# A change to a kernel

A Trainium2 kernel in raw Bass. Each change is traced through the code before it is run; then its result is given, and at the end why.

## The inputs

From the reference program:

~~~python
D_MODEL = 2048
BATCH = 1
SEQ = 256
DEPTH = 1
A_HEADS = 16
A_HEAD_DIM = 128
A_PATTERNS = ((128, 1), (512, 4), (2048, 16))
A_BLOCK = 128
A_WIDTH = A_HEADS * A_HEAD_DIM
B_HEADS = 16
Q_LORA = 512
KV_LORA = 512
QK_NOPE = 128
QK_ROPE = 64
V_HEAD = 128
ROPE_THETA = 10000.0
Q_BLOCK = 128
N_KEYS = 128
N_EXPERTS = N_KEYS * N_KEYS
PEER_HEADS = 8
PEER_QDIM = 256
PEER_TOPK = 16
PEER_CHUNK = 128
LN_EPS = 1e-5
RMS_EPS = 1e-6
ALPHA = (2.0 * DEPTH) ** 0.25
BETA = (8.0 * DEPTH) ** -0.25
NEG = -1e30
IN_SIZES = (A_WIDTH, A_WIDTH, A_WIDTH, Q_LORA, KV_LORA, QK_ROPE, 2 * D_MODEL)
IN_WIDTH = sum(IN_SIZES)
IN_SPLITS = tuple(int(v) for v in np.cumsum(IN_SIZES)[:-1])
kernel_name = 'hybrid_dilated_mla_peer_deepnorm'
~~~

The reference program's inputs, by name, type and shape:

~~~text
x: float32 [1, 256, 2048]
w_in: float32 [1, 2048, 11328]
b_gates: float32 [1, 4096]
a_w_out: float32 [1, 2048, 2048]
mla_q_norm: float32 [1, 512]
mla_w_uq: float32 [1, 512, 3072]
mla_kv_norm: float32 [1, 512]
mla_w_ukv: float32 [1, 512, 4096]
mla_w_out: float32 [1, 2048, 2048]
w_out: float32 [1, 2048, 2048]
ln1_g: float32 [1, 2048]
ln1_b: float32 [1, 2048]
peer_w_query: float32 [1, 2048, 2048]
peer_sub_keys_1: float32 [1, 128, 128]
peer_sub_keys_2: float32 [1, 128, 128]
peer_expert_down: float32 [1, 16384, 2048]
peer_expert_up: float32 [1, 16384, 2048]
ln2_g: float32 [1, 2048]
ln2_b: float32 [1, 2048]
~~~

## The kernel

This version passes the check below. Parts that the changes do not touch are left out, as marked.

~~~python
import math
from contextlib import ExitStack
import numpy as np
import concourse.bass as bass
from concourse import mybir
F32 = mybir.dt.float32
F32R = mybir.dt.float32r
U32 = mybir.dt.uint32
ALU = mybir.AluOpType
ACT = mybir.ActivationFunctionType
AX_X = mybir.AxisListType.X
P = 128
T = 256
TT = T // P
D = 2048
KD = D // P
HEADS = 16
LORA = 512
KL = LORA // P
ROPE = 64
NOPE = 128
NKEYS = 128
PEER_HEADS = 8
TOPK = 16
# ... lines 25 to 38 left out
T_WQ = T_WO + KD
T_DN = T_WQ + KD
T_UP = T_DN + NKEYS
N_TILES = T_UP + NKEYS
HALF = 1024
WIDE = 384
UNITS = PEER_HEADS * TT
BLANKS = NKEYS // 4
ROUTED = 16
DENSE = T - ROUTED
ROUTED_AT = P - ROUTED
GROUPS = P // ROUTED
COLUMNS = SLOTS // GROUPS
# ... lines 52 to 63 stand in the diff
C_ONE = C_ID + P
C_IOTA = C_ONE + P
C_SLOPE = C_IOTA + TOPK
C_TOKEN = C_SLOPE + HEADS
N_CONST = C_TOKEN + 16
S_BG, S_QN, S_KN, S_G1, S_B1 = 0, 2 * KD, 2 * KD + KL, 2 * KD + 2 * KL, 3 * KD + 2 * KL
N_SMALL = 4 * KD + 2 * KL + 8
class Tile:
    def __init__(self, const, i=0, step=0):
        self.const, self.i, self.step = const, i, step
        self.par = const % 2
        self.n = i * step + const if step else const
        self.pair = i * (step // 2) + const // 2 if step else const // 2
    def next(self):
        return Tile(self.const + 1, self.i, self.step)
    def half(self, hf):
        return self.n * 2 + hf
    def slot(self, hf):
        return 2 * self.par + hf
class Chain:
    def __init__(self, eng, sem):
        self.eng, self.sem, self.base, self.k = eng, sem, 0, 0
    def link(self, ins):
        ins.then_inc(self.sem, 1)
        self.k += 1
        self.eng.wait_ge(self.sem, self.base + self.k)
# ... lines 90 to 96 left out
def build(nc, stream, x_t, const_in, small_in, keys_t, ln2, rows_dram, y_out, a_dram, g_dram):
    ctx = ExitStack()
    def sb(name, shape, dt=F32, stack=ctx):
        return stack.enter_context(nc.sbuf_tensor(name, shape, dt))
    def sem(name):
        return ctx.enter_context(nc.semaphore(name))
    raw = sb("raw", [P, 4, HALF])
    w_first = sb("w_first", [P, 2, 2, HALF], F32R)
    sb("gap_w", [P, 32])
    w_second = sb("w_second", [P, 2, 2, HALF], F32R)
    w_hi = [(w_first, w_second)[s % 2][:, 0, s // 2, :] for s in range(4)]
    w_lo = [(w_first, w_second)[s % 2][:, 1, s // 2, :] for s in range(4)]
    small = sb("small", [P, N_SMALL])
# ... lines 110 to 117 stand in the diff
    mix_mem = ExitStack()
    b_hi = sb("b_hi", [P, KD, T], F32R, mix_mem)
    b_lo = sb("b_lo", [P, KD, T], F32R, mix_mem)
    gate_a = sb("gate_a", [P, KD, T], F32, mix_mem)
    gate_b = sb("gate_b", [P, KD, T], F32, mix_mem)
    lat = sb("lat", [P, 2 * KL, T], F32, mix_mem)
# ... lines 124 to 138 left out
    down_mem = ExitStack()
    qp = sb("qp", [P, KD, T], F32, down_mem)
    keys = sb("keys", [P, 2, NKEYS], F32, down_mem)
# ... lines 142 to 149 left out
    sc = sb("sc", [P, TT, 2 * PEER_HEADS, NKEYS], F32, down_mem)
    act4 = sb("act4", [P, 2, 4, T], F32, down_mem)
    work = sb("work", [P, TOPK * TOPK], F32, down_mem)
    cand = sb("cand", [P, TOPK * TOPK], F32, down_mem)
    pick = sb("pick", [P, 2, TOPK, TOPK], F32, down_mem)
    val = sb("val", [P, 3, TOPK], F32, down_mem)
    idx = sb("idx", [P, 3, TOPK], U32, down_mem)
    idx2 = sb("idx2", [P, 2, TOPK], U32, down_mem)
    idx_f = sb("idx_f", [P, 4, TOPK], F32, down_mem)
    slot = sb("slot", [P, 2, TOPK], F32, down_mem)
# ... lines 160 to 165 stand in the diff
    up_mem = ExitStack()
    a_in = sb("a_in", [P, 2, 4, T], F32, up_mem)
    g_in = sb("g_in", [P, 2, 4, T], F32, up_mem)
    m_f = sb("m_f", [P, 2, T], F32, up_mem)
    m_hi = sb("m_hi", [P, 2, T], F32R, up_mem)
    m_lo = sb("m_lo", [P, 2, T], F32R, up_mem)
# ... lines 172 to 179 left out
    ps = ctx.enter_context(nc.psum_tensor("ps", [P, 8 * 512], F32))
    acc = [ps[:, 0:1024], ps[:, 1024:2048]]
# ... lines 182 to 186 left out
    raw_in = [sem(f"raw_in{s}") for s in range(4)]
    hi_ready, lo_ready, half_used = sem("hi_ready"), sem("lo_ready"), sem("half_used")
    acc_free = [sem("acc_free0"), sem("acc_free1")]
    x_in, par_in, keys_in, ln2_in = [sem(f"x_in{q}") for q in range(4)], sem("par_in"), sem("keys_in"), sem("ln2_in")
    par_in2 = sem("par_in2")
    x_hi, x_lo, vt_ready, vt_mm, v_ready = sem("x_hi"), sem("x_lo"), sem("vt_ready"), sem("vt_mm"), sem("v_ready")
    eps_ok, sum_ready, u_ready = sem("eps_ok"), sem("sum_ready"), sem("u_ready")
    ev_q, ev_v = sem("ev_q"), sem("ev_v")
    s_ready, max_ready, p_ready, pn_ready = sem("s_ready"), sem("max_ready"), sem("p_ready"), sem("pn_ready")
    pt_ready, pts_ready, o_ready, o_hi, o_lo = sem("pt_ready"), sem("pts_ready"), sem("o_ready"), sem("o_hi"), sem("o_lo")
    sq_ready, ms_ready, var_ready, std_ready = sem("sq_ready"), sem("ms_ready"), sem("var_ready"), sem("std_ready")
    cn_ready, c_hi_r, c_lo_r, kr_ready, rope_q = sem("cn_ready"), sem("c_hi_r"), sem("c_lo_r"), sem("kr_ready"), sem("rope_q")
    mix_f, mix_hi, mix_lo = sem("mix_f"), sem("mix_hi"), sem("mix_lo")
    r_hi_r, r_lo_r, cols_hi, cols_lo = sem("r_hi_r"), sem("r_lo_r"), sem("cols_hi"), sem("cols_lo")
    csum_ready, gain_ready, q_ready, q_scaled, q_done = (
        sem("csum_ready"), sem("gain_ready"), sem("q_ready"), sem("q_scaled"), sem("q_done"))
    r_ready, mean_ready, cen_ready, csq_ready, cvar_ready = sem("r_ready"), sem("mean_ready"), sem("cen_ready"), sem("csq_ready"), sem("cvar_ready")
    h1_ready, h1_hi, h1_lo = sem("h1_ready"), sem("h1_hi"), sem("h1_lo")
    sc_mm, sc_ready, ht_mm, ht_ready = sem("sc_mm"), sem("sc_ready"), sem("ht_mm"), sem("ht_ready")
    a_out = [sem("a_out0"), sem("a_out1")]
    top_ready, gexp_ready, slots_ready = sem("top_ready"), sem("gexp_ready"), sem("slots_ready")
# ... lines 208 to 221 stand in the diff
    def list_col(k, h):
        return k % GROUPS, 2 * h + k // GROUPS
    r_sq = h1_n.rearrange("p t (q n) -> p (t q) n", q=2)
    q_s, k_s, qr_s = head[:, 0, :], head[:, 1, :], head[:, 3, :]
    v_s = head[:, 2, :].rearrange("p (b n) -> p b n", b=TT)
    g_view = g_dram.rearrange("(n j) p t -> n p j t", j=4)
# ... lines 228 to 243 left out
    def _(sp):
        def x_part(q):
            sp.dma_start(res[:, 4 * q:4 * q + 4, :], x_t[:, 4 * q:4 * q + 4, :]).then_inc(x_in[q], 16)
# ... lines 247 to 268 left out
    def _(pool):
        pool.wait_ge(x_in[3], 16)
        pool.dma_start(small[:], small_in).then_inc(par_in, 16)
# ... lines 272 to 282 left out
        for k in range(KD):
            pool.wait_ge(h1_lo, k + 1)
            ins = pool.tensor_scalar(res[:, k, :], res[:, k, :], small[:, S_B1 + k:S_B1 + k + 1], None, ALU.add)
            ins.then_inc(h1_ready, 1)
        pool.wait_ge(h1_lo, KD)
        pool.dma_start(ln2_s[:], ln2.partition_broadcast(P)).then_inc(ln2_in, 16)
        def loads(i, b):
            pool.dma_start(a_in[:, b], a_dram[i * 2 + b]).then_inc(ag_in[b], 16)
# ... lines 291 to 298 left out
        def scatter(tt, h, k):
            n = ROUTED_AT if tt else P
            j, c = list_col(k, h)
            pool.indirect_dma_start(out=g_cell, out_offset=bass.IndirectOffsetOnAxis(ap=lists[0:n, tt, 1, j, c:c + 1], axis=0),
                                    in_=lists[0:n, tt, 2, j, c:c + 1].bitcast(F32), in_offset=None,
                                    compute_op=ALU.add).then_inc(g_put[tt], 16)
# ... lines 305 to 309 left out
        def put_pair(c):
# ... lines 311 to 314 left out
            for c in (c, c + 1):
                pool.indirect_dma_start(out=g_cell, out_offset=bass.IndirectOffsetOnAxis(ap=routed[:, 1, c:c + 1], axis=0),
                                        in_=val_b[:, c:c + 1], in_offset=None, compute_op=ALU.add).then_inc(b_put, 16)
# ... lines 318 to 340 left out
        for b in range(2):
            pool.wait_ge(a_out[b], 32)
            loads(0, b)
        with pool.Fori(1, NKEYS // 8) as i:
            for b in range(2):
                pool.wait_ge(m_ready, i * 8 + (4 * b + 4))
                pool.wait_ge(a_out[b], i * 16 + 32)
                loads(i, b)
    @block.scalar
    def _(act):
        for b in range(2):
            act.sem_inc(acc_free[b], 1)
            act.sem_inc(a_out[b], 16)
        def hi(t, halves=(0, 1), moved=False):
            for hf in halves:
                act.wait_ge(raw_in[t.slot(hf)], t.pair * 16 + 16)
                act.wait_ge(half_used, t.half(hf) + 1)
                act.activation(weights(t, hf, moved)[0], raw[:, t.slot(hf), :], ACT.Copy).then_inc(hi_ready, 1)
        def done(t):
            act.wait_ge(half_used, t.half(1) + 1 + HALVES_FREE)
        def exps(a, with_sum):
# ... lines 362 to 365 left out
            act.activation(logit[:, 128:384], logit[:, 128:384], ACT.Exp, bias=stat[:, 1:2], **z).then_inc(p_ready, 1)
        def pt_copy(a):
            act.wait_ge(pt_ready, a + 1)
            act.activation(p_t[:], ps_p[:, 0:384], ACT.Copy).then_inc(pts_ready, 1)
        def out_hi(a, dst):
            act.wait_ge(o_ready, a + 1)
            act.activation(dst, ps_o[:, 0:T], ACT.Copy).then_inc(o_hi, 1)
        for q in range(4):
            act.wait_ge(x_in[q], 16)
            act.activation(a_hi[:, 4 * q:4 * q + 4, :], res[:, 4 * q:4 * q + 4, :], ACT.Copy).then_inc(x_hi, 1)
            if q in (0, 2):
                hi(Tile(0), (q // 2,))
        def v_copy(a):
            act.wait_ge(vt_mm, a + 1)
            act.activation(v_s, ps_m[:, 0:T].rearrange("p (b n) -> p b n", b=TT), ACT.Copy).then_inc(v_ready, 1)
        def head_a(h, first):
# ... lines 382 to 384 left out
            act.activation(q_s, acc[t.par][:, 0:T], ACT.Copy).then_inc(acc_free[t.par], 1)
# ... lines 386 to 390 left out
            act.activation(k_s, acc[t.par][:, 0:T], ACT.Copy).then_inc(acc_free[t.par], 1)
# ... lines 392 to 396 left out
            act.activation(v_t[:], acc[t.par][:, 0:T], ACT.Copy).then_inc(acc_free[t.par], 1)
# ... lines 398 to 403 left out
            act.activation(gate_a[:, h, :], acc[t.par][:, 0:T], ACT.Identity, bias=small[:, one(h)]).then_inc(acc_free[t.par], 1)
# ... lines 405 to 408 left out
        def squares(c):
            t = Tile(T_LAT + KL * c + KL - 1)
            act.wait_ge(acc_free[t.par], t.pair + 2)
# ... lines 412 to 416 left out
        def norm_hi(c):
            act.wait_ge(cn_ready, c + 1)
            act.activation(c_hi[:, KL * c:KL * c + KL, :], lat[:, KL * c:KL * c + KL, :], ACT.Copy).then_inc(c_hi_r, 1)
        for m in range(2 * KL):
            t = Tile(T_LAT + m)
            hi(t.next())
# ... lines 423 to 427 left out
            act.activation(lat[:, m, :], acc[t.par][:, 0:T], ACT.Copy).then_inc(acc_free[t.par], 1)
# ... lines 429 to 432 left out
        hi(Tile(T_LAT + 2 * KL + 1))
        norm_hi(0)
        hi(Tile(T_LAT + 2 * KL + 2))
        norm_root(1)
        def gates(i, b, first):
            t = Tile(T_GB + b, i, 2) if not first else Tile(T_GB + 2 * i + b)
            if not first or i or b:
                hi(t.next())
# ... lines 441 to 444 left out
            act.activation(gate_b[:, one(i * 2 + b), :], acc[t.par][:, 0:T].rearrange("p (o t) -> p o t", o=1), ACT.Sigmoid,
                           bias=small[:, one(i * 2 + (KD + b))]).then_inc(acc_free[t.par], 1)
# ... lines 447 to 452 left out
        def head_b(h, first, a):
            t = Tile(T_MLA, h, 2) if not first else Tile(T_MLA)
            hi(t.next())
# ... lines 456 to 458 left out
            A = acc[t.par]
            act.activation(q_s, A[:, 0:T], ACT.Copy).then_inc(ev_q, 1)
            act.activation(k_s, A[:, 512:512 + T], ACT.Copy)
            act.activation(v_t[:], A[:, 768:1024], ACT.Copy).then_inc(ev_v, 1)
            t = t.next()
            hi(t.next())
            if not first:
                out_hi(a - 1, a_hi[:, h - 1, :])
# ... lines 467 to 471 left out
        def mix(i, b, first):
            t = Tile(T_MO + b, i, 2) if not first else Tile(T_MO + b)
            hi(t.next())
            if first and b == 0:
                pt_copy(2 * HEADS - 1)
                out_hi(2 * HEADS - 1, a_hi[:, HEADS - 1, :])
            act.wait_ge(mix_f, i * 2 + (b + 1))
            act.activation(b_hi[:, i * 2 + b, :], lat[:, b, :], ACT.Copy).then_inc(mix_hi, 1)
# ... lines 480 to 486 left out
        act.activation(r_hi[:, :, T:T + 1], small[:, S_G1:S_G1 + KD].rearrange("p (k o) -> p k o", o=1), ACT.Copy)
        act.activation(r_hi[:, :, T + 1:T + 2], small[:, S_B1:S_B1 + KD].rearrange("p (k o) -> p k o", o=1), ACT.Copy).then_inc(cols_hi, 1)
        with act.Fori(0, KD // 2) as i:
            for b in range(2):
                t = Tile(T_WO + b, i, 2)
                hi(t.next())
                act.wait_ge(acc_free[t.par], t.pair + 2)
                act.activation(r_hi[:, one(i * 2 + b), 0:T], res[:, one(i * 2 + b), :], ACT.Copy,
                               scale=small[:, one(i * 2 + (S_G1 + b))]).then_inc(r_hi_r, 1)
        def square(q):
            act.wait_ge(cen_ready, q + 1)
            act.activation(r_sq[:, q, :].rearrange("p (a t) -> p a t", a=4), res[:, 4 * q:4 * q + 4, :], ACT.Square).then_inc(csq_ready, 1)
        def gains(b):
            t = Tile(T_WQ + b)
            done(t)
# ... lines 502 to 508 stand in the diff
        for b in range(KD):
            hi(Tile(T_WQ + b).next())
            if b == 0:
                square(0)
                square(1)
# ... lines 514 to 523 left out
        for k in h1_part(KD - 1):
            h1_high(k)
        for b in (KD - 1, KD):
            for j in q_part(b):
                q_shift(j)
        for g in range(8):
# ... lines 530 to 570 stand in the diff
                if last and b == 7:
                    break
                hi(t.next(), moved=not first or b > 0)
                n = i * 8 + b if not last else NKEYS - 8 + b
                m_high(n + 1, (b + 1) % 2)
        up_tiles(0, False, True)
        with act.Fori(1, NKEYS // 8 - 1) as i:
# ... lines 578 to 581 left out
        for tt in range(TT):
            act.wait_ge(nmean_ready, tt + 1)
            for c in range(4):
                act.activation(junk[:, c, :], y_s[:, tt, 512 * c:512 * c + 512], ACT.Square, bias=moment[:, tt, 0:1],
                               accum_out=squares_s[:, tt, c:c + 1]).then_inc(act_step, 1)
            act.wait_ge(act_step, 5 * tt + 4)
            act.activation(junk[:, 0, 0:4], squares_s[:, tt, :], ACT.Identity, accum_out=moment[:, tt, 1:2]).then_inc(act_step, 1)
            act.wait_ge(act_step, 5 * tt + 5)
            act.activation(moment[:, tt, 2:3], moment[:, tt, 1:2], ACT.Sqrt, bias=stat[:, 14:15], scale=1.0 / D).then_inc(sd_ready, 1)
    @block.vector
    def _(dve):
        ch = Chain(dve, dve_step)
        link = ch.link
        dve.sem_inc(lo_ready, HALVES_FREE)
        dve.sem_inc(o_lo, 1)
        dve.sem_inc(m_ready, 8)
        def lo(t, halves=(0, 1), moved=False):
            for hf in halves:
                s = t.slot(hf)
                dve.wait_ge(hi_ready, t.half(hf) + 1)
                high, low = weights(t, hf, moved)
                dve.tensor_tensor(low, raw[:, s, :], high.bitcast(F32), ALU.subtract).then_inc(lo_ready, 1)
        def done(t):
            dve.wait_ge(half_used, t.half(1) + 1 + HALVES_FREE)
        def softmax(a, dilated, h):
            dve.wait_ge(s_ready, a + 1)
            if dilated:
                link(dve.scalar_tensor_tensor(out=logit[:], in0=col(C_D, 384), scalar=cst[:, bass.ds(h + C_SLOPE, 1)],
                                              in1=col(C_NA, 384), op0=ALU.mult, op1=ALU.add))
                link(dve.scalar_tensor_tensor(out=logit[:], in0=ps_s[:, 0:384], scalar=SCALE_A, in1=logit[:],
                                              op0=ALU.mult, op1=ALU.add))
            else:
                link(dve.scalar_tensor_tensor(out=logit[:], in0=ps_s[:, 0:384], scalar=SCALE_B, in1=col(C_NB, 384),
                                              op0=ALU.mult, op1=ALU.add))
# ... lines 616 to 626 left out
        def out_lo(a, dst, hi_part):
            dve.wait_ge(o_hi, a + 1)
            dve.tensor_tensor(dst, ps_o[:, 0:T], hi_part, ALU.subtract).then_inc(o_lo, 1)
        dve.memset(stat[:, 14:15], LN_EPS).then_inc(eps_ok, 1)
        for q in range(4):
            dve.wait_ge(x_hi, q + 1)
            dve.tensor_tensor(a_lo[:, 4 * q:4 * q + 4, :], res[:, 4 * q:4 * q + 4, :], a_hi[:, 4 * q:4 * q + 4, :].bitcast(F32),
                              ALU.subtract).then_inc(x_lo, 1)
            if q in (0, 2):
                lo(Tile(0), (q // 2,))
        def head_a(h, first):
            t = Tile(T_QKVG, h, 4) if not first else Tile(0)
            lo(t.next())
            t = t.next()
            lo(t.next())
            t = t.next()
            lo(t.next())
# ... lines 644 to 646 left out
            lo(t.next())
# ... lines 648 to 656 left out
        def rotary(t, src, dst, signal, copied=None):
# ... lines 658 to 663 left out
            dve.tensor_tensor(rot[:, 1, :], src[ROPE:P], col(C_ROPE, T)[ROPE:P], ALU.mult).then_inc(acc_free[t.par], 1)
            dve.wait_ge(acc_free[t.par], t.pair + 2)
            dve.tensor_tensor(dst, rot[:, 0, :], rot[:, 1, :], ALU.add).then_inc(signal, 1)
        def norm_var(c):
            dve.wait_ge(ms_ready, c + 1)
            dve.tensor_scalar(rstd[c][:], (ps_m, ps_s)[c][:, 0:T], 1.0 / LORA, RMS_EPS, ALU.mult, ALU.add).then_inc(var_ready, 1)
# ... lines 670 to 678 left out
        def norm_lo(c):
            dve.wait_ge(c_hi_r, c + 1)
            s = slice(KL * c, KL * c + KL)
            dve.tensor_tensor(c_lo[:, s, :], lat[:, s, :], c_hi[:, s, :].bitcast(F32), ALU.subtract).then_inc(c_lo_r, 1)
# ... lines 683 to 697 left out
        rotary(t, acc[t.par][:, 0:T], kr_s[0:ROPE, :], kr_ready)
        lo(Tile(T_GB + 2))
        norm_inverse(1)
        lo(Tile(T_GB + 3))
        norm_apply(1)
        lo(Tile(T_GB + 4))
        norm_lo(1)
        with dve.Fori(2, KD // 2) as i:
            for b in range(2):
                lo(Tile(T_GB + b, i, 2).next())
        def head_b(h, first, a):
            t = Tile(T_MLA, h, 2) if not first else Tile(T_MLA)
            lo(t.next())
            rotary(t, acc[t.par][:, T:2 * T], qr_s[0:ROPE, :], rope_q, a - (HEADS - 1))
            t = t.next()
            lo(t.next())
            done(t)
            dve.tensor_tensor(gate_a[:, h, :], acc[t.par][:, 0:T], gate_a[:, h, :], ALU.mult).then_inc(acc_free[t.par], 1)
            if not first:
                out_lo(a - 1, a_lo[:, h - 1, :], a_hi[:, h - 1, :].bitcast(F32))
# ... lines 718 to 723 left out
        def mix(i, b, first):
            t = Tile(T_MO + b, i, 2) if not first else Tile(T_MO + b)
            lo(t.next())
            if first and b == 0:
                out_lo(2 * HEADS - 1, a_lo[:, HEADS - 1, :], a_hi[:, HEADS - 1, :].bitcast(F32))
            done(t)
            dve.tensor_tensor(gate_b[:, i * 2 + b, :], acc[t.par][:, 0:T], gate_b[:, i * 2 + b, :],
                              ALU.mult).then_inc(acc_free[t.par], 1)
            dve.wait_ge(acc_free[t.par], t.pair + 2)
            dve.tensor_tensor(lat[:, b, :], gate_b[:, i * 2 + b, :], gate_a[:, i * 2 + b, :], ALU.add).then_inc(mix_f, 1)
            dve.wait_ge(mix_hi, i * 2 + (b + 1))
            dve.tensor_tensor(b_lo[:, i * 2 + b, :], lat[:, b, :], b_hi[:, i * 2 + b, :].bitcast(F32),
                              ALU.subtract).then_inc(mix_lo, 1)
# ... lines 737 to 743 left out
        for c, at in enumerate((S_G1, S_B1)):
            ins = dve.tensor_tensor(r_lo[:, :, T + c:T + c + 1], small[:, at:at + KD].rearrange("p (k o) -> p k o", o=1),
                                    r_hi[:, :, T + c:T + c + 1].bitcast(F32), ALU.subtract)
        ins.then_inc(cols_lo, 1)
        with dve.Fori(0, KD // 2) as i:
            for b in range(2):
                t = Tile(T_WO + b, i, 2)
                lo(t.next())
                done(t)
                dve.scalar_tensor_tensor(out=res[:, i * 2 + b, :], in0=res[:, i * 2 + b, :], scalar=ALPHA, in1=acc[t.par][:, 0:T],
                                         op0=ALU.mult, op1=ALU.add).then_inc(acc_free[t.par], 1)
                dve.wait_ge(acc_free[t.par], t.pair + 2)
                dve.tensor_tensor(run[:, b, :], run[:, b, :], res[:, i * 2 + b, :], ALU.add).then_inc(sum_ready, 1)
                dve.wait_ge(r_hi_r, i * 2 + (b + 1))
                dve.scalar_tensor_tensor(out=r_lo[:, one(i * 2 + b), 0:T], in0=res[:, one(i * 2 + b), :],
                                         scalar=small[:, one(i * 2 + (S_G1 + b))], in1=r_hi[:, one(i * 2 + b), 0:T].bitcast(F32),
                                         op0=ALU.mult, op1=ALU.subtract).then_inc(r_lo_r, 1)
        def center(q):
            s = slice(4 * q, 4 * q + 4)
            dve.tensor_tensor(res[:, s, :], res[:, s, :], n_mean[:].rearrange("p (a t) -> p a t", a=1).to_broadcast([P, 4, T]),
                              ALU.add).then_inc(cen_ready, 1)
        def add_squares(q):
            dve.wait_ge(csq_ready, q + 1)
            link(dve.tensor_tensor(r_sq[:, 0, :], r_sq[:, 0, :], r_sq[:, q, :], ALU.add))
        def less_mean(b):
            t = Tile(T_WQ + b)
            dve.wait_ge(gain_ready, b + 1)
            dve.scalar_tensor_tensor(out=qp[:, b, :], in0=n_mean[:], scalar=gain[:, b, 0:1], in1=acc[t.par][:, 0:T],
                                     op0=ALU.mult, op1=ALU.add).then_inc(q_ready, 1)
            dve.sem_inc(acc_free[t.par], 1)
        def q_scale(j):
            dve.wait_ge(q_ready, j + 1)
            dve.tensor_tensor(qp[:, j, :], qp[:, j, :], n_rstd[:], ALU.mult).then_inc(q_scaled, 1)
        def h1_scale(k):
            dve.scalar_tensor_tensor(out=res[:, k, :], in0=res[:, k, :], scalar=small[:, S_G1 + k:S_G1 + k + 1],
                                     in1=n_rstd[:], op0=ALU.mult, op1=ALU.mult).then_inc(u_ready, 1)
# ... lines 780 to 787 stand in the diff
                dve.wait_ge(mean_ready, 1)
                link(dve.tensor_scalar(n_mean[:], ps_m[:, 0:T], -1.0 / D, None, ALU.mult))
                center(0)
                center(1)
            if b in (1, 2):
# ... lines 793 to 797 left out
            if b == 4:
                add_squares(3)
                dve.sem_inc(csum_ready, 1)
            if b == 6:
                dve.wait_ge(mean_ready, 2)
                dve.tensor_scalar(n_rstd[:], ps_s[:, 0:T], 1.0 / D, LN_EPS, ALU.mult, ALU.add).then_inc(cvar_ready, 1)
# ... lines 804 to 809 left out
                q_scale(j)
            less_mean(b)
            for k in h1_part(b - 1):
                h1_low(k)
        for j in q_part(KD):
# ... lines 815 to 821 stand in the diff
        def cols(v):
            return v.rearrange("p (o b) -> p o b", o=1).to_broadcast([P, TOPK, TOPK])
        def first8(lists):
            own_wait()
            for v, ix, src, rest in lists:
                ins = dve.max(out=v[:, 0:8], in_=src)
            link(ins)
            own_wait()
            for v, ix, src, rest in lists:
                dve.max_index(out=ix[:, 0:8], in_max=v[:, 0:8], in_values=src)
                ins = dve.match_replace(out=rest, in_to_replace=v[:, 0:8], in_values=src, imm_value=-3e38)
            link(ins)
        def next8(lists):
            own_wait()
            for v, ix, src, rest in lists:
                ins = dve.max(out=v[:, 8:16], in_=rest)
            link(ins)
        def next8_at(lists):
            own_wait()
            for v, ix, src, rest in lists:
                ins = dve.max_index(out=ix[:, 8:16], in_max=v[:, 8:16], in_values=rest)
            link(ins)
        def own_wait():
            dve.memset(carrier[:, 0:1], 0.0)
        both_halves = [(val[:, s, :], idx[:, s, :], cand[:, NKEYS * s:NKEYS * s + NKEYS], work[:, NKEYS * s:NKEYS * s + NKEYS])
                       for s in range(2)]
        pairs = [(val[:, 2, :], idx[:, 2, :], cand[:], work[:])]
        def key_lists(h, tt):
            link(dve.tensor_copy(cand[:].rearrange("p (s n) -> p s n", s=2), sc[:, tt, 2 * h:2 * h + 2, :]))
        def pair_list():
            link(dve.tensor_tensor(cand[:].rearrange("p (a b) -> p a b", b=TOPK), rows(val[:, 0, :]), cols(val[:, 1, :]), ALU.add))
        def top_score():
            dve.tensor_scalar(stat[:, 4:5], val[:, 2, 0:1], -1.0, None, ALU.mult).then_inc(top_ready, 1)
        four = [P, 2, TOPK, TOPK]
        def expert_picks():
            dve.tensor_scalar(idx2[:, 0, :], idx[:, 2, :], 4, None, ALU.logical_shift_right)
            link(dve.tensor_scalar(idx2[:, 1, :], idx[:, 2, :], 15, None, ALU.bitwise_and))
            dve.tensor_copy(idx_f[:, 0:2, :], idx[:, 0:2, :])
            link(dve.tensor_copy(idx_f[:, 2:4, :], idx2[:]))
            link(dve.tensor_tensor(pick[:], idx_f[:, 2:4, :].rearrange("p s (a o) -> p s a o", o=1).to_broadcast(four),
                                   iota[:, 0:TOPK].rearrange("p (s o b) -> p s o b", s=1, o=1).to_broadcast(four), ALU.is_equal))
        def by_group(v):
            return v.rearrange("p (f j) -> p f j", f=TOPK // GROUPS)
        def top_experts(u, h, tt):
            def to(n):
                return lists[:, tt, n, :, 2 * h:2 * h + 2].rearrange("p j f -> p f j")
            link(dve.tensor_tensor(pick[:], pick[:], idx_f[:, 0:2, :].rearrange("p s (o b) -> p s o b", o=1).to_broadcast(four),
                                   ALU.mult))
            link(dve.tensor_reduce(slot[:], pick[:], AX_X, ALU.add))
            if tt:
                dve.scalar_tensor_tensor(out=to(0), in0=by_group(slot[:, 0, :]), scalar=float(NKEYS), in1=by_group(slot[:, 1, :]),
                                         op0=ALU.mult, op1=ALU.add)
            link(dve.tensor_scalar(slot[:, 0, :], slot[:, 0, :], float(T), col(C_TOKEN + tt, 1), ALU.mult, ALU.add))
            dve.wait_ge(gexp_ready, u + 1)
            link(dve.reciprocal(stat[:, 15:16], stat[:, 5:6]))
            dve.scalar_tensor_tensor(out=to(1), in0=by_group(slot[:, 1, :]), scalar=float(T * NKEYS), in1=by_group(slot[:, 0, :]),
                                     op0=ALU.mult, op1=ALU.add)
            dve.tensor_scalar(to(2).bitcast(F32), by_group(val[:, 2, :]), stat[:, 15:16], None, ALU.mult).then_inc(slots_ready, 1)
            dve.wait_ge(slots_ready, u + 1)
        def dot(d):
            if d == 0:
                dve.wait_ge(rows_in, 16 * GROUPS)
            dve.wait_ge(row_in[d % ROW_BUFS], 16 * (d // ROW_BUFS) + 16)
            dve.scalar_tensor_tensor(out=row_buf[d % ROW_BUFS], in0=row_buf[d % ROW_BUFS], scalar=1.0, in1=h_rows[:], op0=ALU.mult, op1=ALU.mult,
                                     accum_out=u_b[:, d:d + 1]).then_inc(dot_ready, 1)
        def gated(half):
# ... lines 888 to 921 stand in the diff
                top_experts(u, h, tt)
            if n in DOT_TILES:
# ... lines 924 to 931 stand in the diff
                              ALU.mult).then_inc(m_ready, 1)
# ... lines 933 to 941 stand in the diff
                if last and b == 7:
                    break
                lo(t.next(), moved=not first or b > 0)
                n = i * 8 + b if not last else NKEYS - 8 + b
                dve.wait_ge(half_used, t.half(0) + HALVES_FREE)
                rnd = i if not last else NKEYS // 8 - 1
                m_mult(n + 1, (rnd + (1 if b < 7 else 2)) * 32, (b + 1) % 8)
                m_low(n + 1, (b + 1) % 2)
        up_tiles(0, False, True)
        with dve.Fori(1, NKEYS // 8 - 1) as i:
            up_tiles(i, False)
        up_tiles(0, True)
        def residual(tt, c):
            o = slice(512 * c, 512 * c + 512)
            dve.wait_ge(y_ready, 4 * tt + c + 1)
            return dve.scalar_tensor_tensor(out=y_s[:, tt, o], in0=h1_n[:, tt, o], scalar=ALPHA,
                                            in1=ps[:, D * tt + 512 * c:D * tt + 512 * c + 512], op0=ALU.mult, op1=ALU.add,
                                            accum_out=sums[:, tt, c:c + 1])
        def mean(tt, ins):
            link(ins)
            link(dve.tensor_reduce(moment[:, tt, 1:2], sums[:, tt, :], AX_X, ALU.add, negate=True))
            link(dve.tensor_scalar(moment[:, tt, 0:1], moment[:, tt, 1:2], 1.0 / D, None, ALU.mult))
            dve.sem_inc(nmean_ready, 1)
        def times_g(tt, c):
            o = slice(512 * c, 512 * c + 512)
            return dve.scalar_tensor_tensor(out=u_s[:, tt, o], in0=y_s[:, tt, o], scalar=moment[:, tt, 0:1], in1=ln2_s[:, 0, o],
                                            op0=ALU.add, op1=ALU.mult)
# ... lines 969 to 972 left out
        def plus_b(tt, c):
            o = slice(512 * c, 512 * c + 512)
            dve.scalar_tensor_tensor(out=u_s[:, tt, o], in0=u_s[:, tt, o], scalar=moment[:, tt, 3:4], in1=ln2_s[:, 1, o],
                                     op0=ALU.mult, op1=ALU.add).then_inc(out_ready, 1)
# ... lines 977 to 984 left out
        ins = times_g(0, 3)
# ... lines 986 to 998 left out
    def _(pe):
        pe.sem_inc(half_used, HALVES_FREE)
        def half_ready(t, hf):
            pe.wait_ge(lo_ready, t.half(hf) + 1 + HALVES_FREE)
        def three(out, w_slot, c0, cn, act_h, act_l, first, last):
            wh, wl = w_hi[w_slot][:, c0:c0 + cn], w_lo[w_slot][:, c0:c0 + cn]
            for q, (w, a) in enumerate(((wh, act_h), (wh, act_l), (wl, act_h))):
                ins = pe.matmul(out, w, a, start=first and q == 0, stop=last and q == 2)
            return ins
        def full(t, ah, al, before=None, n=T):
            pe.wait_ge(acc_free[t.par], t.pair + 1)
            for hf in range(2):
                half_ready(t, hf)
                for k in range(KD // 2):
                    kk = hf * (KD // 2) + k
                    if before is not None and kk in before:
                        before[kk]()
                    ins = three(acc[t.par][:, 0:n], t.slot(hf), P * k, P, ah[:, kk, 0:n], al[:, kk, 0:n], kk == 0, kk == KD - 1)
                ins.then_inc(half_used, 1)
        def up_proj(t):
            A = acc[t.par]
            pe.wait_ge(acc_free[t.par], t.pair + 1)
            half_ready(t, 0)
            for m in range(2):
                for k in range(KL):
                    ins = three(A[:, T * m:T * m + T], t.slot(0), LORA * m + P * k, P, c_hi[:, k, :], c_lo[:, k, :], k == 0, k == KL - 1)
            ins.then_inc(half_used, 1)
# ... lines 1026 to 1030 left out
            ins.then_inc(half_used, 1)
# ... lines 1032 to 1052 left out
        def quarters(sem):
            return {4 * q: lambda q=q: pe.wait_ge(sem, q + 1) for q in range(4)}
        def head_a(h, first):
# ... lines 1056 to 1066 left out
            pe.wait_ge(acc_free[0], u.pair + 2)
            pe.wait_ge(acc_free[1], u.pair + 2)
# ... lines 1069 to 1072 left out
            pe.wait_ge(acc_free[u.par], u.pair + 2)
# ... lines 1074 to 1084 left out
        for m in range(2 * KL + 1):
            full(Tile(T_LAT + m), a_hi, a_lo)
# ... lines 1087 to 1092 left out
        with pe.Fori(0, KD // 2) as i:
            for b in range(2):
                full(Tile(T_GB + b, i, 2), a_hi, a_lo)
# ... lines 1096 to 1099 left out
        def head_b(h, first, a):
# ... lines 1101 to 1105 left out
            full(t, b_hi, b_lo)
# ... lines 1107 to 1116 left out
        full(Tile(T_MO), a_hi, a_lo, {
# ... lines 1118 to 1120 left out
        full(Tile(T_MO + 1), a_hi, a_lo)
        with pe.Fori(1, KD // 2) as i:
            for b in range(2):
                full(Tile(T_MO + b, i, 2), a_hi, a_lo)
        pe.wait_ge(mix_lo, KD - 1)
        full(Tile(T_WO), b_hi, b_lo, {15: lambda: pe.wait_ge(mix_lo, KD)})
        full(Tile(T_WO + 1), b_hi, b_lo)
        with pe.Fori(1, KD // 2) as i:
            for b in range(2):
                full(Tile(T_WO + b, i, 2), b_hi, b_lo)
# ... lines 1131 to 1145 left out
        for b in range(KD):
            hooks = {k: lambda k=k: r_block(k) for k in range(KD)} if b == 0 else {8: square_sum} if b == 5 else None
            full(Tile(T_WQ + b), r_hi, r_lo, hooks, T + 2)
        pe.wait_ge(keys_in, 16)
        for g in range(8):
            tt, c0 = g % 2, 4 * (g // 2)
            pe.wait_ge(q_done, c0 + 4)
            if g >= 4:
                pe.wait_ge(sc_ready, g - 3)
# ... lines 1155 to 1157 left out
            ins.then_inc(sc_mm, 1)
        for g in range(8):
            tt, c0 = g % 2, 4 * (g // 2)
            pe.wait_ge(sc_ready, g + 5) if g < 4 else pe.wait_ge(ht_ready, g - 3)
            pe.wait_ge(h1_ready, c0 + 4)
            for c in range(4):
# ... lines 1164 to 1172 stand in the diff
            pe.wait_ge(mlo_ready, n + 1)
            for hf in range(2):
                half_ready(t, hf)
                high, low = weights(t, hf, moved)
                for tt in range(TT):
                    s = slice(P * tt, P * tt + P)
                    for q, (m, w) in enumerate(((m_hi, high), (m_hi, low), (m_lo, high))):
                        for c in range(2):
                            o = D * tt + HALF * hf + 512 * c
                            ins = pe.matmul(ps[:, o:o + 512], m[:, b % 2, s], w[:, 512 * c:512 * c + 512],
                                            start=first and q == 0, stop=False, skip_group_check=True)
                ins.then_inc(half_used, 1)
        def up_bank(t, b, tt, c):
# ... lines 1186 to 1188 left out
            high, low = weights(t, c // 2, True)
            pe.matmul(ps[:, o:o + 512], m_hi[:, b % 2, s], high[:, w], start=False, stop=False, skip_group_check=True)
            pe.matmul(ps[:, o:o + 512], m_hi[:, b % 2, s], low[:, w], start=False, stop=False, skip_group_check=True)
            return pe.matmul(ps[:, o:o + 512], m_lo[:, b % 2, s], high[:, w], start=False, stop=False, skip_group_check=True)
        for b in range(8):
            up(Tile(T_UP + b), b, b, b > 1, b == 0)
        with pe.Fori(1, NKEYS // 8 - 1) as i:
            for b in range(8):
                up(Tile(T_UP + b, i, 8), i * 8 + b, b)
        for b in range(6):
            up(Tile(T_UP + NKEYS - 8 + b), NKEYS - 8 + b, b)
        last = (Tile(N_TILES - 2), Tile(N_TILES - 1))
        for b, t in enumerate(last):
            pe.wait_ge(mlo_ready, NKEYS - 1 + b)
            for c in range(4):
                if c % 2 == 0:
                    half_ready(t, c // 2)
# ... lines 1206 to 1242 left out
def _stream(w_in, a_w_out, mla_w_uq, mla_w_ukv, mla_w_out, w_out, w_query, down, up):
# ... lines 1244 to 1254 left out
    dn = down.reshape(NKEYS, NKEYS, KD, P).transpose(1, 3, 2, 0).reshape(NKEYS, P, D)
# ... lines 1256 to 1278 left out
    args.append(nc.dram_tensor("a_dram", (NKEYS // 4, P, 4, T), F32).ap())
# ... lines 1280 to 1283 left out
~~~

## The check

Each version is built for the chip and then run in the instruction-level simulator with its race detector on. The run must end, and the outputs must be finite and agree with the reference within bounds. A version can fail by a data race, a semaphore race, a deadlock, NaN or inf, wrong values, a read of memory that it has not written, or a refusal by the build. The simulator fills memory that was never written with NaN and refuses most reads of bytes that still belong to an earlier tile.

## Change 1, to the kernel above

~~~diff
--- before.py
+++ after.py
@@ -52,12 +52,12 @@
 ROW_BUFS = 4
 FIRST_UNITS = [(1, h) for h in range(5)]
 LATER_UNITS = [(1, 5), (0, 0), (1, 6), (0, 1), (1, 7)] + [(0, h) for h in range(2, 8)]
-FETCH_AT = [34, 45, 56, 63, 71, 78, 85, 89, 93, 96, 101, 105]
-PAIR_AT = [112, 120, 128, 136, 144, 152, 160, 168]
-DOT_TILES = [46, 51, 56, 61, 66, 71] + list(range(75, 95, 2))
-GELU_TILES = [79, 87, 95]
+FETCH_AT = [48, 64, 77, 86, 96, 104, 109, 112, 117, 121, 124, 128]
+PAIR_AT = [134, 139, 144, 149, 155, 160, 165, 170]
+DOT_TILES = [52, 58, 64, 70, 76, 82] + list(range(85, 105, 2))
+GELU_TILES = [89, 97, 105]
 GELU_COLS = [slice(0, 8), slice(8, 12), slice(12, 16)]
-UNIT_AT = [4 * u if u < 8 else 32 + 5 * (u - 8) for u in range(UNITS)] + [72]
+UNIT_AT = [0] + [5 * u - 4 if u < 8 else 36 + 6 * (u - 8) for u in range(1, UNITS)] + [84]
 C_D, C_NA, C_NB, C_C = 0, 384, 768, 1152
 C_ROPE = 1536
 C_ID = C_ROPE + T
@@ -110,8 +110,8 @@
     stat = sb("stat", [P, 16])
     carrier = sb("carrier", [P, 16])
     sb("gap_a", [P, 96])
-    a_hi = sb("a_hi", [P, KD, T], F32R)
-    a_lo = sb("a_lo", [P, KD, T], F32R)
+    a_all = sb("a_all", [P, KD, 2 * T], F32R)
+    a_hi, a_lo = a_all[:, :, 0:T], a_all[:, :, T:2 * T]
     res = sb("res", [P, KD, T])
     cst = sb("cst", [P, N_CONST])
     sb("gap_b", [P, 80])
@@ -160,6 +160,7 @@
     lists = sb("lists", [P, TT, 3, GROUPS, COLUMNS], U32, down_mem)
     routed = sb("routed", [P, 3, COLUMNS], U32, down_mem)
     h_rows = sb("h_rows", [P, D], F32, down_mem)
+    part = sb("part", [P, 2, DENSE], F32, down_mem)
     u_b = sb("u_b", [P, COLUMNS], F32, down_mem)
     val_b = sb("val_b", [P, COLUMNS], F32, down_mem)
     down_mem.close()
@@ -208,14 +209,16 @@
     blank_ready, g_zero, g_put = sem("blank_ready"), sem("g_zero"), [sem("g_put0"), sem("g_put1")]
     pad_ready = sem("pad_ready")
     ones_ready, rows_in, routed_in, row_in = sem("ones_ready"), sem("rows_in"), sem("routed_in"), [sem(f"row_in{b}") for b in range(ROW_BUFS)]
+    part_ready, sum_done, gelu_done = sem("part_ready"), sem("sum_done"), sem("gelu_done")
     dot_ready, ub_gelu, vb_ready, b_put = sem("dot_ready"), sem("ub_gelu"), sem("vb_ready"), sem("b_put")
     ag_in = [sem("ag_in0"), sem("ag_in1")]
     m_ready, mhi_ready, mlo_ready, y_ready = sem("m_ready"), sem("mhi_ready"), sem("mlo_ready"), sem("y_ready")
     nmean_ready, sd_ready, out_ready, y_done = (
         sem("nmean_ready"), sem("sd_ready"), sem("out_ready"), sem("y_done"))
     dve_step, act_step = sem("dve_step"), sem("act_step")
-    up_hi = a_hi.rearrange("p k t -> p (k t)")[:, 16:16 + 2 * HALF].rearrange("p (s n) -> p s n", s=2)
-    up_lo = a_lo.rearrange("p k t -> p (k t)")[:, 16:16 + 2 * HALF].rearrange("p (s n) -> p s n", s=2)
+    a_flat = a_all.rearrange("p k t -> p (k t)")
+    up_hi = a_flat[:, 16:16 + 2 * HALF].rearrange("p (s n) -> p s n", s=2)
+    up_lo = a_flat[:, KD * T + 16:KD * T + 16 + 2 * HALF].rearrange("p (s n) -> p s n", s=2)
     def weights(t, hf, moved=False):
         return (up_hi[:, t.par, :], up_lo[:, t.par, :]) if moved and hf else (w_hi[t.slot(hf)], w_lo[t.slot(hf)])
     row_buf = [m.rearrange("p k t -> p (k t)")[:, D * b:D * b + D] for m in (qp, res) for b in range(2)]
@@ -502,7 +505,8 @@
             act.activation(gain[:, b, :], acc[t.par][:, T:T + 2], ACT.Copy).then_inc(gain_ready, 1)
         def h1_high(k):
             act.wait_ge(u_ready, k + 1)
-            act.activation(a_hi[:, k, :], res[:, k, :], ACT.Identity, bias=small[:, S_B1 + k:S_B1 + k + 1]).then_inc(h1_hi, 1)
+            act.activation(a_all[:, k, 0:DENSE], res[:, k, 0:DENSE], ACT.Identity,
+                           bias=small[:, S_B1 + k:S_B1 + k + 1]).then_inc(h1_hi, 1)
         def q_shift(j):
             act.wait_ge(q_scaled, j + 1)
             act.activation(qp[:, j, :], qp[:, j, :], ACT.Identity, bias=gain[:, j, 1:2]).then_inc(q_done, 1)
@@ -530,41 +534,47 @@
             act.wait_ge(sc_mm, g + 1)
             act.activation(sc[:, g % 2, 4 * (g // 2):4 * (g // 2) + 4, :], spare[g % 4].rearrange("p (a n) -> p a n", a=4),
                            ACT.Copy).then_inc(sc_ready, 1)
+        hi(Tile(T_DN + 1))
         for g in range(8):
             act.wait_ge(ht_mm, g + 1)
             act.activation(h1_n[:, g % 2, 512 * (g // 2):512 * (g // 2) + 512], spare[g % 4], ACT.Copy).then_inc(ht_ready, 1)
         def m_high(n, par):
             act.wait_ge(m_ready, n + 1 + 8)
             act.activation(m_hi[:, par, :], m_f[:, par, :], ACT.Copy).then_inc(mhi_ready, 1)
-        def gelu(t, b, rnd):
+        def copy_low(n):
+            t = Tile(T_DN + n)
             done(t)
-            if b % 4 == 0:
-                act.wait_ge(a_out[b // 4], rnd * 16 + 16)
-            act.activation(act4[:, b // 4, b % 4, 0:DENSE], acc[t.par][:, 0:DENSE], ACT.Gelu).then_inc(acc_free[t.par], 1)
-            if b % 4 == 3:
-                act.wait_ge(acc_free[t.par], t.pair + 2)
-                act.dma_start(a_dram[rnd * 2 + b // 4], act4[:, b // 4, :, :]).then_inc(a_out[b // 4], 16)
+            act.activation(part[:, t.par, :], acc[t.par][:, DENSE:2 * DENSE], ACT.Copy).then_inc(part_ready, 1)
+        def gelu(n):
+            b = n // 4 % 2
+            act.wait_ge(sum_done, n + 1)
+            if n % 4 == 0:
+                act.wait_ge(a_out[b], n // 8 * 16 + 16)
+            act.activation(act4[:, b, n % 4, 0:DENSE], part[:, Tile(T_DN + n).par, :], ACT.Gelu).then_inc(gelu_done, 1)
+            if n % 4 == 3:
+                act.wait_ge(gelu_done, n + 1)
+                act.dma_start(a_dram[n // 4], act4[:, b, :, :]).then_inc(a_out[b], 16)
         def top_exp(u):
             act.wait_ge(top_ready, u + 1)
             act.activation(val[:, 2, :], val[:, 2, :], ACT.Exp, bias=stat[:, 4:5], accum_out=stat[:, 5:6]).then_inc(gexp_ready, 1)
         act.wait_ge(ones_ready, 1)
-        for n in range(NKEYS - 8):
+        top_exp(0)
+        for n in range(NKEYS):
             t = Tile(T_DN + n)
-            hi(t.next())
-            if n + 1 in UNIT_AT[1:]:
+            if n:
+                hi(t.next())
+                gelu(n - 1)
+            if n + 1 in UNIT_AT[2:]:
                 top_exp(UNIT_AT.index(n + 1) - 1)
             if n in GELU_TILES:
                 half = GELU_TILES.index(n)
                 c = GELU_COLS[half]
                 act.wait_ge(dot_ready, c.stop)
                 act.activation(val_b[:, c], u_b[:, c], ACT.Gelu).then_inc(ub_gelu, 1)
-            gelu(t, n % 8, n // 8)
-        for b in range(8):
-            t = Tile(T_DN + NKEYS - 8 + b)
-            hi(t.next())
-            if b == 7:
+            if n == NKEYS - 1:
                 m_high(0, 0)
-            gelu(t, b, NKEYS // 8 - 1)
+            copy_low(n)
+        gelu(NKEYS - 1)
         def up_tiles(i, last, first=False):
             for b in range(8):
                 t = Tile(T_UP + b, i, 8) if not last else Tile(T_UP + NKEYS - 8 + b)
@@ -780,8 +790,8 @@
         def h1_low(k):
             dve.wait_ge(u_ready, k + 1)
             dve.wait_ge(h1_hi, k + 1)
-            dve.scalar_tensor_tensor(out=a_lo[:, k, :], in0=res[:, k, :], scalar=small[:, S_B1 + k:S_B1 + k + 1],
-                                     in1=a_hi[:, k, :].bitcast(F32), op0=ALU.add, op1=ALU.subtract).then_inc(h1_lo, 1)
+            dve.scalar_tensor_tensor(out=a_all[:, k, DENSE:2 * DENSE], in0=res[:, k, 0:DENSE], scalar=small[:, S_B1 + k:S_B1 + k + 1],
+                                     in1=a_all[:, k, 0:DENSE].bitcast(F32), op0=ALU.add, op1=ALU.subtract).then_inc(h1_lo, 1)
         for b in range(KD):
             lo(Tile(T_WQ + b).next())
             if b == 0:
@@ -815,7 +825,7 @@
             q_scale(j)
         for k in h1_part(KD - 1):
             h1_low(k)
-        dve.wait_ge(sc_ready, 8)
+        dve.wait_ge(sc_ready, 2)
         dve.memset(act4[:, :, :, DENSE:T], 1.0).then_inc(ones_ready, 1)
         def rows(v):
             return v.rearrange("p (a o) -> p a o", o=1).to_broadcast([P, TOPK, TOPK])
@@ -888,34 +898,53 @@
             c = GELU_COLS[half]
             dve.wait_ge(ub_gelu, half + 1)
             dve.tensor_tensor(val_b[:, c], val_b[:, c], routed[:, 2, c].bitcast(F32), ALU.mult).then_inc(vb_ready, 1)
-        for n in range(NKEYS - 8):
+        def add_low(n):
+            t = Tile(T_DN + n)
+            dve.wait_ge(part_ready, n + 1)
+            dve.tensor_tensor(part[:, t.par, :], acc[t.par][:, 0:DENSE], part[:, t.par, :], ALU.add).then_inc(sum_done, 1)
+            dve.sem_inc(acc_free[t.par], 1)
+        key_lists(0, 1)
+        first8(both_halves)
+        next8(both_halves)
+        next8_at(both_halves)
+        pair_list()
+        first8(pairs)
+        lo(Tile(T_DN + 1))
+        next8(pairs)
+        next8_at(pairs)
+        top_score()
+        expert_picks()
+        dve.wait_ge(sc_ready, 8)
+        top_experts(0, 0, 1)
+        for n in range(1, NKEYS - 1):
+            add_low(n - 1)
             lo(Tile(T_DN + n).next())
-            u = next((u for u in range(UNITS) if n < UNIT_AT[u + 1]), UNITS)
+            u = next((u for u in range(1, UNITS) if n < UNIT_AT[u + 1]), UNITS)
             h, tt = u % PEER_HEADS, 1 - u // PEER_HEADS
             at = n - UNIT_AT[u]
             tiles = UNIT_AT[u + 1] - UNIT_AT[u] if u < UNITS else 0
             if tiles and at == 0:
                 key_lists(h, tt)
                 first8(both_halves)
-                if tiles == 4:
-                    next8(both_halves)
             elif tiles and at == 1:
+                next8(both_halves)
+                next8_at(both_halves)
                 if tiles == 5:
-                    next8(both_halves)
-                next8_at(both_halves)
-                pair_list()
-                if tiles == 4:
-                    first8(pairs)
+                    pair_list()
             elif tiles and at == 2:
+                if tiles == 6:
+                    pair_list()
+                first8(pairs)
                 if tiles == 5:
-                    first8(pairs)
+                    next8(pairs)
+            elif tiles == 6 and at == 3:
                 next8(pairs)
-                if tiles == 4:
-                    next8_at(pairs)
-                    top_score()
-                    expert_picks()
+                next8_at(pairs)
             elif tiles == 5 and at == 3:
                 next8_at(pairs)
+                top_score()
+                expert_picks()
+            elif tiles == 6 and at == 4:
                 top_score()
                 expert_picks()
             elif tiles and at == tiles - 1:
@@ -924,8 +953,6 @@
                 dot(DOT_TILES.index(n))
             if n - 1 in GELU_TILES:
                 gated(GELU_TILES.index(n - 1))
-        for b in range(7):
-            lo(Tile(T_DN + NKEYS - 8 + b).next())
         def m_mult(n, blk, b):
             dve.wait_ge(ag_in[(b // 4) % 2], blk)
             dve.tensor_tensor(m_f[:, b % 2, :], a_in[:, (b // 4) % 2, b % 4, :], g_in[:, (b // 4) % 2, b % 4, :],
@@ -933,9 +960,11 @@
         def m_low(n, par):
             dve.wait_ge(mhi_ready, n + 1)
             dve.tensor_tensor(m_lo[:, par, :], m_f[:, par, :], m_hi[:, par, :].bitcast(F32), ALU.subtract).then_inc(mlo_ready, 1)
+        add_low(NKEYS - 2)
         lo(Tile(T_UP))
         m_mult(0, 32, 0)
         m_low(0, 0)
+        add_low(NKEYS - 1)
         def up_tiles(i, last, first=False):
             for b in range(8):
                 t = Tile(T_UP + b, i, 8) if not last else Tile(T_UP + NKEYS - 8 + b)
@@ -1164,9 +1193,24 @@
                 ins = pe.transpose(spare[g % 4][:, P * c:P * c + P], res[:, c0 + c, P * tt:P * tt + P], ident)
             ins.then_inc(ht_mm, 1)
         pe.wait_ge(h1_lo, KD)
+        def down(t):
+            pe.wait_ge(acc_free[t.par], t.pair + 1)
+            both, high = acc[t.par][:, 0:2 * DENSE], acc[t.par][:, 0:DENSE]
+            for hf in range(2):
+                half_ready(t, hf)
+                for k in range(KD // 2):
+                    kk = hf * (KD // 2) + k
+                    wh, wl = w_hi[t.slot(hf)][:, P * k:P * k + P], w_lo[t.slot(hf)][:, P * k:P * k + P]
+                    if kk < KD - 1:
+                        pe.matmul(both, wh, a_all[:, kk, 0:2 * DENSE], start=kk == 0, stop=False)
+                        ins = pe.matmul(high, wl, a_all[:, kk, 0:DENSE], start=False, stop=False)
+                    else:
+                        pe.matmul(high, wl, a_all[:, kk, 0:DENSE], start=False, stop=False)
+                        ins = pe.matmul(both, wh, a_all[:, kk, 0:2 * DENSE], start=False, stop=True)
+                ins.then_inc(half_used, 1)
         with pe.Fori(0, NKEYS // 8) as i:
             for b in range(8):
-                full(Tile(T_DN + b, i, 8), a_hi, a_lo, n=DENSE)
+                down(Tile(T_DN + b, i, 8))
         for t in (Tile(T_UP - 2), Tile(T_UP - 1)):
             pe.wait_ge(acc_free[t.par], t.pair + 2)
         def up(t, n, b, moved=True, first=False):
~~~

### Trace

1. The diff, hunk by hunk.
- Constants: `FETCH_AT`, `PAIR_AT`, `DOT_TILES`, `GELU_TILES` move later; `UNIT_AT` becomes [0, 1, 6, 11, …, 31, 36, 42, …, 78, 84].
- `a_hi`/`a_lo` become views of one `a_all` [P, 16, 512] F32R, same bytes.
- New `part` [P, 2, 240] F32 in `down_mem`.
- New semaphores `part_ready`, `sum_done`, `gelu_done`; `up_hi`/`up_lo` are cut from `a_flat`.
- ACT `h1_high` writes `a_all[:, k, 0:240]`.
- ACT: `hi(Tile(T_DN + 1))` and `top_exp(0)` are hoisted; `copy_low` and `gelu` are new.
- DVE `h1_low` writes `a_all[:, k, 240:480]`.
- DVE waits `sc_ready >= 2` instead of 8 before the `act4` memset.
- DVE: `add_low`, unit 0 hoisted, units of 5 and 6 tiles, tail loop removed, `add_low(126)` and `add_low(127)` around `lo(Tile(T_UP))`.
- PE: `down` replaces `full`; outputs `acc[par][:, 0:480]` and `[:, 0:240]`.

2. Space and legality. `part` is 2·240·4 = 1920 bytes per partition; the total cannot be formed from the printed lines. The 480-column output is 1920 bytes from column 0 or 1024, inside bank 0 or bank 2. `add_low` has one PSUM input and one SBUF input, which VectorE allows.

3. PSUM arithmetic. At kk = 0 `both` has `start=True`; the Trainium skill (PSUM — Partial Sum Buffer) states that this clears the bank's bits and sets those written, here columns 0..479. `high` then accumulates on 0..239. Columns 0..239 hold wh·hi + wl·hi, 240..479 hold wh·lo. Their sum equals the three products of `three`. Columns 0:480 of each k are written by `h1_high`/`h1_low`, and `pe.wait_ge(h1_lo, KD)` precedes `down`.

4. Bank sharing. Can ACT and DVE touch one bank together? `copy_low(n)` follows `done(t)`; `add_low(n)` waits `part_ready >= n+1`, so the two reads are serial. The question left is how PE regains the bank.

5. Release of `acc`. The old `gelu` carried `.then_inc(acc_free[t.par], 1)` on the instruction that read PSUM. Now:
`dve.tensor_tensor(part…, acc[t.par][:, 0:DENSE], …).then_inc(sum_done, 1)`
`dve.sem_inc(acc_free[t.par], 1)`
There is no wait between them. The Trainium skill (PSUM — Partial Sum Buffer) warns that a sequencer-only increment is no completion signal, so `acc_free` alone does not order the read of bank 0 against `down(n+2)`. Does another line order it before the first matmul? `down(n+2)` also runs `half_ready(t, 0)`, which needs `lo(n+2)`. In trip m = n+1 DVE runs `add_low(n)` and then `lo(Tile(T_DN + n+1).next())` = `lo(n+2)`, which waits `hi_ready` for tile n+2. On ACT, trip n+1 runs `hi(n+2)` before `gelu(n)`, so `hi(n+2)` does not follow `sum_done >= n+1`. The only order is that `lo(n+2)`, with its attached increment, is a later VectorE instruction than `add_low(n)`.

6. Is that order enough? The same page states that VectorE's queue is strict FIFO and that attached updates fire on completion. `add_low(n)` only reads `acc`; the two `lo` instructions follow it on the same datapath. `q_scale`-era code shows the same release form in `less_mean`, and there too `lo(Tile(T_WQ + b).next())` with its `lo_ready` increment stands between the read and the next `full` into that bank. So the gate is `lo_ready`. Trips: `add_low(0)` then `lo(2)` gates `down(2)`; `add_low(63)`, `lo(65)`; `add_low(125)`, `lo(127)` gates `down(127)`. Closed for the loop, resting on in-order VectorE execution.

7. The tail. PE waits `acc_free >= pair + 2` for tiles 126 and 127, then `up` for `T_UP` writes all of `ps` with `start=True`. Its gates are `mlo_ready >= 1` and `half_ready`. DVE order: `add_low(126)`, `lo(T_UP)`, `m_mult(0)`, `m_low(0)`, `add_low(127)`. `add_low(126)` is followed by `m_low`'s increment, so it is covered. `add_low(127)` comes after `lo(T_UP)` and `m_low(0)`. The only signal PE takes after it is the bare `dve.sem_inc(acc_free[…], 1)`. The wait on `part_ready >= 128` orders ACT's copy, but the `tensor_tensor` reading `acc[par][:, 0:240]` may be in flight when the increment fires. `up` with hf = 0, tt = 0 writes columns 0..1023 at once; hf = 1 writes 1024..2047 after `half_ready(T_UP, 1)`, met already by `lo(T_UP)`. Whichever parity tile 127 has, its bank is written with nothing attached to the completion of that read. No printed line closes this: an unordered PE write against a DVE read of PSUM.

8. `part` reuse. `copy_low(n)` overwrites the slot read by `gelu(n-2)` on the same engine; a `gelu_done` wait lies between only for n−2 ≡ 2 or 3 mod 4. `done(n)` needs `lo(n)`, which needs `hi(n)`, issued before `gelu(n-2)` in trip n−1, so no cross-engine path covers it. It is a write after a read on ScalarE's FIFO queue; this is a second, weaker suspect, met at `copy_low(2)`. Against `add_low(n-2)` it is closed by `gelu(n-2)` waiting `sum_done`.

9. Deadlock. ACT `hi(T_DN+1)` needs `half_used` from earlier tiles only and precedes the `ht_mm` copies; DVE `lo(T_DN+1)` is not needed by the transposes. `top_exp(0)` needs `top_score`, issued before `wait_ge(sc_ready, 8)`. Unit 1: `top_score` at n = 4, `top_exp(1)` at ACT n = 5 (6 in `UNIT_AT[2:]`, index 2 − 1), `top_experts` at DVE n = 5 after `add_low(4)`; `copy_low(4)` is in ACT trip 4. Unit 15: `top_score` at 82, `top_exp` at 83. `dot_ready` reaches 8 at n = 87, 12 at 95, 16 at 103, before 89, 97, 105. In the tail, `m_high(0)` precedes `copy_low(127)` and needs `m_mult(0)`, which waits `ag_in[0] >= 32` from loads gated on `a_out[0] >= 32`, early. `gelu(126)` needs `add_low(126)`, issued first. No cycle appears.

10. Early `sc`. `key_lists(0, 1)` reads `sc[:, 1, 0:2]`, written at g = 1, so `sc_ready >= 2` covers it; later units follow the wait for 8. Whether `act4`, `cand` or `lists` overlay memory still live at that time depends on lines left out. `up_hi`/`up_lo` at 16..2064 and 4112..6160 are disjoint, and are written by `hi` after `done(127)` on ACT. How `FETCH_AT` and `PAIR_AT` are consumed is left out.

11. Weighing. Values, shapes and counts agree, and no cycle is found. The loop's release of `acc` is covered by `lo_ready`. The last release, after `add_low(127)`, rests on a sequencer increment alone, which leaves the first `up` matmuls unordered against a PSUM read on every schedule; the same-engine reuse of `part` points to the same class. The forecast is a data race.

Verdict before the run: it fails with a data race (chance of passing: 36 in 100).

### Result

The version failed with a data race.

~~~text
PsumBankConflict: PSUM bank conflict (core 0): PE WRITE(ps) and the earlier DVE READ(ps) both use PSUM bank 0, partitions 0-31, and nothing orders them: the earlier instruction is DVE instruction #1877 and engine PE is only synchronized with DVE instructions through #1876.
Prior Instruction I-6523 : DVE TensorTensor wait:S[part_ready]>=128 out=[dt.float32@part_set:[[480, 128], [1, 240]]] in=[dt.float32@ps_set:[[4096, 128], [1, 240]], dt.float32@part_set:[[480, 128], [1, 240]]] op=AluOpType.add  update:S[sum_done]++1
Current Instruction I-10046 :  PE Matmult wait:S[lo_ready]>=599 out=[dt.float32@ps_set:[[4096, 128], [1, 512]]] in=[dt.float32r@w_first_set+1024:[[4096, 128], [1, 512]], dt.float32r@m_hi_set:[[512, 128], [1, 128]]] start_tensor_calc=True stop_tensor_calc=False tile_size=(128, 128) tile_position=(0, 0) 
~~~

## Trying a fix

Step 7 found this: DVE #1877, waiting `part_ready` >= 128, is `add_low(NKEYS - 1)`, and PE is ordered only through #1876. The first `up` matmul therefore needs the increment attached to that read; a PE wait for `sum_done` at `NKEYS` supplies it without stalling DVE.

~~~diff
--- before.py
+++ after.py
@@ -1212,4 +1212,5 @@
             for b in range(8):
                 down(Tile(T_DN + b, i, 8))
+        pe.wait_ge(sum_done, NKEYS)
         for t in (Tile(T_UP - 2), Tile(T_UP - 1)):
             pe.wait_ge(acc_free[t.par], t.pair + 2)
~~~

`sum_done` rises once per `add_low`, 128 times in all, so the wait covers the last PSUM read and, through `part_ready`, ACT's copy before it. `add_low(127)` needs `copy_low(127)`, `m_high(0)` and `m_low(0)`, none of which needs an `up` matmul, so no cycle forms. The remaining risk is a later fault that this one hid, in the overlays or in the fetch and pair schedules of left-out lines. Chance of passing: 86 in 100.

The patched version passed the check.

The run confirms that a PE wait for `sum_done` at `NKEYS` closes the reported conflict and that no cycle forms in the simulator; the patched version was not run on a chip. It is a cure: the count is attached to the read itself. It gives up only the overlap of that read with the first `up` matmuls, which was the fault. The bare `sem_inc` stays in `add_low`, as in `less_mean`. For every read but the last, a later attached increment covers it; for `add_low(127)` the cover is the `sum_done` increment on the read itself, which PE now waits for.

## Why change 1 failed

The Trainium skill (PSUM — Partial Sum Buffer) gives the rule: a sequencer-only increment can fire before the engine instruction ahead of it completes, while an attached one fires on completion. Before the change, `gelu` carried `acc_free` on the instruction that read PSUM, so PE's wait for `pair + 2` covered the last read too. By the same page, an overlap on a chip raises `PSUM_COLLISION` and mostly gives the reader wrong data; how often the two overlap there was not measured.

The trace in hindsight. Step 7 decided it, with the right pair; the message settles the open parity as bank 0.

Step 8 is false in "no cross-engine path covers it": `copy_low(n-1)` follows `gelu(n-2)` and raises `part_ready`, `add_low(n-1)` raises `sum_done`, and `gelu(n-1)` waits `sum_done >= n` before `copy_low(n)`. The patched version keeps this reuse of `part` unchanged and passes, so it is no second fault, and step 11's "points to the same class" falls with it. Step 10's "written by `hi`" holds for `up_hi`; `up_lo` is written by `lo` on DVE.

The message's "only synchronized with DVE instructions through #1876" supports step 6's in-order cover as the checker's rule. Steps 2, 9 (`ag_in`, "early") and 10 rested on left-out lines; the patched version clears them for the simulator.

To carry over. When a change releases a PSUM bank with a bare `sem_inc` after the reading instruction, with no wait on that read and no drain between them, find for every trip, the last one above all, an increment attached to that read or to a later compute instruction (or a drain) of the same engine, which PE waits on, directly or through another engine, before rewriting the bank.
